# A change to a kernel

A Trainium2 kernel in Tile. Each change is traced through the code before it is run; then its result is given, and at the end why.

## The inputs

From the reference program:

~~~python
D_MODEL = 1024
BATCH = 1
SEQ = 2048
DEPTH = 2
N_A = DEPTH // 2
N_B = DEPTH - N_A
RET_HEADS = 4
RET_QK_DIM = D_MODEL // RET_HEADS
RET_V_DIM = 2 * RET_QK_DIM
RET_V_TOTAL = RET_HEADS * RET_V_DIM
RET_CHUNK = 128
A_IN_WIDTH = 2 * D_MODEL + 2 * RET_V_TOTAL
SWA_HEAD_DIM = 64
SWA_Q_HEADS = D_MODEL // SWA_HEAD_DIM
SWA_KV_HEADS = SWA_Q_HEADS // 8
SWA_GROUP = SWA_Q_HEADS // SWA_KV_HEADS
SWA_Q_WIDTH = SWA_Q_HEADS * SWA_HEAD_DIM
KV_WIDTH = SWA_KV_HEADS * SWA_HEAD_DIM
WINDOW = 128
BLOCK = 128
REL_BUCKETS = 32
REL_MAX_DIST = 128
EPS = 1e-6
kernel_name = "yoco_retention_swa_sink_hybrid"
_drawn_inputs = setup_inputs
def setup_inputs(seed: int = 0) -> dict:
    key = jax.random.key(seed)
    ks = jax.random.split(key, 13)
    def nrm(k, shape, scale):
        return jax.random.normal(k, shape, jnp.float32) * scale
    return {
        "x": nrm(ks[0], (BATCH, SEQ, D_MODEL), 1.0),
        "a_norm_g": 1.0 + nrm(ks[1], (N_A, D_MODEL), 0.02),
        "a_w_in": nrm(ks[2], (N_A, D_MODEL, A_IN_WIDTH), D_MODEL ** -0.5),
        "a_w_out": nrm(ks[3], (N_A, RET_V_TOTAL, D_MODEL), RET_V_TOTAL ** -0.5),
        "kv_norm_g": 1.0 + nrm(ks[4], (D_MODEL,), 0.02),
        "w_kv": nrm(ks[5], (D_MODEL, 2 * KV_WIDTH), D_MODEL ** -0.5),
        "k_norm_g": 1.0 + nrm(ks[6], (SWA_HEAD_DIM,), 0.02),
        "rel_bias": nrm(ks[7], (REL_BUCKETS, SWA_Q_HEADS), 0.5),
        "b_norm_g": 1.0 + nrm(ks[8], (N_B, D_MODEL), 0.02),
        "b_w_in": nrm(ks[9], (N_B, D_MODEL, 2 * SWA_Q_WIDTH), D_MODEL ** -0.5),
        "b_q_norm_g": 1.0 + nrm(ks[10], (N_B, SWA_HEAD_DIM), 0.02),
        "b_sinks": nrm(ks[11], (N_B, SWA_Q_HEADS), 1.0),
        "b_w_out": nrm(ks[12], (N_B, SWA_Q_WIDTH, D_MODEL), SWA_Q_WIDTH ** -0.5),
    }
def setup_inputs(seed=0):
    import zlib
    import numpy as np
    out = dict(_drawn_inputs(seed))
    spreads = {}
    factors = {'kv_norm_g': 8.0, 'k_norm_g': 8.0, 'b_norm_g': 8.0, 'b_q_norm_g': 8.0, 'b_sinks': 56.228}
    for name, (base, spread) in spreads.items():
        noise = np.random.default_rng([zlib.crc32(name.encode()), seed]).standard_normal(out[name].shape)
        drawn = base * np.exp(spread * noise) if base else spread * noise
        out[name] = __import__('jax').numpy.asarray(drawn.astype(out[name].dtype))
    for name, factor in factors.items():
        out[name] = (out[name] * factor).astype(out[name].dtype)
    return out
~~~

## The kernel

This version passes the check below.

~~~python
import math
from contextlib import ExitStack
import numpy as np
import concourse.bass as bass
import concourse.tile as tile
from concourse import mybir
from concourse.masks import make_identity
from concourse._compat import with_exitstack
F32 = mybir.dt.float32
F32R = mybir.dt.float32r
BF16 = mybir.dt.bfloat16
AF = mybir.ActivationFunctionType
ALU = mybir.AluOpType
AX = mybir.AxisListType
P = 128
D = 1024
KT = D // P
T = 512
MT = T // P
RH = 4
DK = 256
DV = 512
HD = 64
QH = 16
KVH = 2
GQ = QH // KVH
EPS = 1e-6
NBUCK = 32
WINDOW = 128
def drive(main, side, ratio):
    main_on = side_on = True
    while main_on or side_on:
        for _ in range(ratio):
            if main_on:
                main_on = next(main, "end") != "end"
        if side_on:
            side_on = next(side, "end") != "end"
@with_exitstack
def tile_yoco(ctx, tc, x, w_a, wo_a, w_kv, w_b, wo_b, ag, kvg, bg, kng, qng,
              relb, sinks, cos_t, sin_t, mask_t, vdec, epsd, onehot, out):
    nc = tc.nc
    S = x.shape[0]
    NG = S // T
    gamC = [float((1.0 - 2.0 ** (-5.0 - h)) ** 128) for h in range(RH)]
    dram = ctx.enter_context(tc.tile_pool(name="dram", bufs=1, space=bass.MemoryType.DRAM))
    const = ctx.enter_context(tc.tile_pool(name="const", bufs=1))
    xtp = ctx.enter_context(tc.tile_pool(name="xtp", bufs=1))
    wp = ctx.enter_context(tc.tile_pool(name="wp", bufs=3))
    x1p = ctx.enter_context(tc.tile_pool(name="x1p", bufs=MT))
    small = ctx.enter_context(tc.tile_pool(name="small", bufs=4))
    pp = ctx.enter_context(tc.tile_pool(name="pp", bufs=4, space=bass.MemoryType.PSUM))
    rr = ctx.enter_context(tc.tile_pool(name="rr", bufs=4, space=bass.MemoryType.PSUM))
    xmid = [dram.tile([P, D], F32, name=f"xmid{i}") for i in range(S // P)]
    ident = const.tile([P, P], F32, name="ident")
    make_identity(nc, ident)
    ident_r = const.tile([P, P], F32R, name="ident_r")
    nc.vector.tensor_copy(ident_r, ident)
    neghalf = const.tile([P, GQ], F32, name="neghalf")
    nc.vector.memset(neghalf, -0.5)
    def bank(name):
        return rr.tile([P, 512], F32, tag="rr", name=name)
    def rsqrt_mean(ss, n, width, name, eps=EPS):
        r = small.tile([P, width], F32, tag=f"r{width}", name=f"r_{name}")
        nc.gpsimd.tensor_scalar(r, ss, 1.0 / n, eps, op0=ALU.mult, op1=ALU.add)
        nc.gpsimd.tensor_tensor(r, r, neghalf[:, :width], op=ALU.pow)
        return r
    def wload(src, cols, name, kscale=None):
        kn = 1024 // cols
        raw = wp.tile([P, kn, cols], F32, tag="raw", name=f"raw_{name}")
        nc.sync.dma_start(raw, src)
        hi = wp.tile([P, kn, cols], F32R, tag="whi", name=f"whi_{name}")
        lo = wp.tile([P, kn, cols], F32R, tag="wlo", name=f"wlo_{name}")
        if kscale is None:
            nc.scalar.copy(hi, raw)
            nc.vector.tensor_tensor(lo, raw, hi.bitcast(F32), op=ALU.subtract)
        else:
            for k in range(kn):
                nc.scalar.mul(hi[:, k, :], raw[:, k, :], kscale[:, k : k + 1])
                nc.vector.scalar_tensor_tensor(
                    lo[:, k, :], raw[:, k, :], kscale[:, k : k + 1], hi[:, k, :].bitcast(F32),
                    op0=ALU.mult, op1=ALU.subtract)
        return hi, lo
    def proj(src, nk, xhi, xlo, feat, evac, name, kscale=None, cols=512):
        kn = 1024 // cols
        bk = [pp.tile([P, 512], F32, tag="pp", name=f"pp_{name}_{m}") for m in range(4)]
        for kp in range(nk // kn):
            hi, lo = wload(src[kp], cols, f"{name}_{kp}",
                           None if kscale is None else kscale[:, kp * kn : (kp + 1) * kn])
            for kk in range(kn):
                k = kp * kn + kk
                st, sp = k == 0, k == nk - 1
                for m in range(4):
                    sl = slice(m * P, (m + 1) * P)
                    o = bk[m][:, :cols]
                    if feat:
                        nc.tensor.matmul(o, hi[:, kk, sl], xhi[:, k, :], start=st, stop=False)
                        nc.tensor.matmul(o, hi[:, kk, sl], xlo[:, k, :], start=False, stop=False)
                        nc.tensor.matmul(o, lo[:, kk, sl], xhi[:, k, :], start=False, stop=sp)
                    else:
                        nc.tensor.matmul(o, xhi[:, k, sl], hi[:, kk, :], start=st, stop=False)
                        nc.tensor.matmul(o, xhi[:, k, sl], lo[:, kk, :], start=False, stop=False)
                        nc.tensor.matmul(o, xlo[:, k, sl], hi[:, kk, :], start=False, stop=sp)
            yield
        for m in range(4):
            evac(m, bk[m])
        yield
    def prep(rows, g, gb, name):
        xhi = xtp.tile([P, KT, T], F32R, tag="xhi", name=f"xhi_{name}")
        xlo = xtp.tile([P, KT, T], F32R, tag="xlo", name=f"xlo_{name}")
        for m in range(MT):
            xin = wp.tile([P, D], F32, tag="raw", name=f"xin_{name}_{m}")
            nc.sync.dma_start(xin, rows(m))
            junk = small.tile([P, D], BF16, tag="junk", bufs=1, name=f"jx_{name}_{m}")
            ss = small.tile([P, 1], F32, tag="ss1", name=f"ssx_{name}_{m}")
            nc.scalar.activation(junk, xin, AF.Square, accum_out=ss)
            r = rsqrt_mean(ss, D, 1, f"x_{name}_{m}")
            if gb is None:
                nc.vector.tensor_scalar_mul(xin, xin, r)
            else:
                nc.vector.scalar_tensor_tensor(xin, xin, r, gb, op0=ALU.mult, op1=ALU.mult)
            sl = slice(m * P, (m + 1) * P)
            for half in range(2):
                tp = bank(f"xt_{name}_{m}_{half}")
                for k in range(4):
                    kk = half * 4 + k
                    nc.tensor.transpose(tp[:, k * P : (k + 1) * P],
                                        xin[:, kk * P : (kk + 1) * P], ident)
                t3 = tp.rearrange("p (k t) -> p k t", k=4)
                ks = slice(half * 4, half * 4 + 4)
                nc.scalar.copy(xhi[:, ks, sl], t3)
                nc.vector.tensor_tensor(xlo[:, ks, sl], t3, xhi[:, ks, sl].bitcast(F32),
                                        op=ALU.subtract)
            yield
        return xhi, xlo
    def out_proj(src, ohi, olo, x1, dst, name):
        for half in range(2):
            hs = slice(half * 512, (half + 1) * 512)
            def evac(m, ps):
                nc.vector.tensor_tensor(x1[m][:, hs], x1[m][:, hs], ps, op=ALU.add)
                if dst is not None and half == 1:
                    nc.sync.dma_start(dst(m), x1[m])
            yield from proj(src[half], 4, ohi, olo, False, evac, f"{name}_{half}")
    def load_x1(rows, name):
        x1 = []
        for m in range(MT):
            t = x1p.tile([P, D], F32, tag="x1", name=f"x1_{name}_{m}")
            nc.sync.dma_start(t, rows(m))
            x1.append(t)
        return x1
    def phase_a(pa):
        cst = pa["const"]
        p1, p2, vp, gp = pa["p1"], pa["p2"], pa["v"], pa["g"]
        agb = cst.tile([P, D], F32, name="agb")
        nc.sync.dma_start(agb, ag.partition_broadcast(P))
        mask = cst.tile([P, P], F32, name="mask")
        nc.sync.dma_start(mask, mask_t)
        vd = cst.tile([P, RH], F32, name="vd")
        nc.sync.dma_start(vd, vdec)
        ep = cst.tile([P, RH], F32, name="ep")
        nc.sync.dma_start(ep, epsd)
        S32 = [cst.tile([P, 2, DV], F32, name=f"S{h}") for h in range(RH)]
        units = [(g, h) for g in range(NG) for h in range(RH)]
        nu = len(units)
        st = {}
        def main(u):
            g, h = units[u]
            n = f"a{u}"
            if h == 0:
                xt = yield from prep(lambda m: x[(g * MT + m) * P : (g * MT + m + 1) * P, :],
                                     g, agb, n)
                cs = p1.tile([P, T], F32, tag="cos", name=f"cos_{n}")
                sn = p1.tile([P, T], F32, tag="sin", name=f"sin_{n}")
                nc.sync.dma_start(cs, cos_t[:, g * T : (g + 1) * T])
                nc.sync.dma_start(sn, sin_t[:, g * T : (g + 1) * T])
                st["g"] = (xt, cs, sn)
            (xhi, xlo), cs, sn = st["g"]
            q = p2.tile([P, 2, T], F32, tag="q", name=f"q_{n}")
            k = p2.tile([P, 2, T], F32, tag="k", name=f"k_{n}")
            held = []
            def evac_qk(m, ps):
                held.append(ps)
                if m % 2:
                    dst = (q, k)[m // 2]
                    p_1, p_2 = held[m - 1], held[m]
                    t = [p2.tile([P, T], F32, tag="th", name=f"th_{n}_{m}_{i}") for i in range(2)]
                    nc.vector.tensor_tensor(dst[:, 0, :], p_1, cs, op=ALU.mult)
                    nc.vector.tensor_tensor(t[1], p_1, sn, op=ALU.mult)
                    nc.vector.tensor_tensor(t[0], p_2, sn, op=ALU.mult)
                    nc.vector.tensor_tensor(dst[:, 1, :], p_2, cs, op=ALU.mult)
                    nc.vector.tensor_tensor(dst[:, 0, :], dst[:, 0, :], t[0], op=ALU.subtract)
                    nc.vector.tensor_tensor(dst[:, 1, :], dst[:, 1, :], t[1], op=ALU.add)
            yield from proj(w_a[h, 0], KT, xhi, xlo, True, evac_qk, f"{n}qk")
            vhi, vlo, gate = [], [], []
            def evac_v(m, ps):
                a = vp.tile([P, DV], F32R, tag="vhi", name=f"vhi_{n}_{m}")
                b = vp.tile([P, DV], F32R, tag="vlo", name=f"vlo_{n}_{m}")
                nc.scalar.mul(a, ps, vd[:, h : h + 1])
                nc.vector.scalar_tensor_tensor(b, ps, vd[:, h : h + 1], a.bitcast(F32),
                                               op0=ALU.mult, op1=ALU.subtract)
                vhi.append(a)
                vlo.append(b)
            yield from proj(w_a[h, 1], KT, xhi, xlo, False, evac_v, f"{n}v")
            def evac_g(m, ps):
                a = gp.tile([P, DV], F32, tag="gate", name=f"gate_{n}_{m}")
                nc.scalar.activation(a, ps, AF.Silu)
                gate.append(a)
            yield from proj(w_a[h, 2], KT, xhi, xlo, False, evac_g, f"{n}g")
            st[u] = (q, k, vhi, vlo, gate)
        def ret(u):
            g, h = units[u]
            n = f"r{u}"
            q, k, vhi, vlo, gate = st.pop(u)
            if h == 0:
                st["x1"] = load_x1(lambda m: x[(g * MT + m) * P : (g * MT + m + 1) * P, :], n)
            ohi = p1.tile([P, 4, T], F32R, tag="ohi", name=f"ohi_{n}")
            olo = p1.tile([P, 4, T], F32R, tag="olo", name=f"olo_{n}")
            sp = bank(f"sc_{n}")
            for c in range(MT):
                sl = slice(c * P, (c + 1) * P)
                for d in range(2):
                    nc.tensor.matmul(sp[:, sl], k[:, d, sl], q[:, d, sl], start=d == 0, stop=d == 1)
            s = p1.tile([P, MT, P], F32, tag="s", name=f"s_{n}")
            nc.vector.tensor_tensor(s, sp.rearrange("p (c i) -> p c i", c=MT),
                                    mask.unsqueeze(1).to_broadcast([P, MT, P]), op=ALU.mult)
            shi = p1.tile([P, MT, P], F32R, tag="shi", name=f"shi_{n}")
            slo = p1.tile([P, MT, P], F32R, tag="slo", name=f"slo_{n}")
            nc.scalar.copy(shi, s)
            nc.vector.tensor_tensor(slo, s, shi.bitcast(F32), op=ALU.subtract)
            qhi = p1.tile([P, 2, T], F32R, tag="qhi", name=f"qhi_{n}")
            qlo = p1.tile([P, 2, T], F32R, tag="qlo", name=f"qlo_{n}")
            nc.scalar.copy(qhi, q)
            nc.vector.tensor_tensor(qlo, q, qhi.bitcast(F32), op=ALU.subtract)
            for c in range(MT):
                C = g * MT + c
                first, last = C == 0, C == NG * MT - 1
                sl = slice(c * P, (c + 1) * P)
                if c % 2 == 0 and not (C + 1 == NG * MT - 1 and False):
                    kp = bank(f"kt_{n}_{c}")
                    for cc in range(2):
                        for d in range(2):
                            nc.tensor.transpose(
                                kp[:, cc * DK + d * P : cc * DK + (d + 1) * P],
                                k[:, d, (c + cc) * P : (c + cc + 1) * P], ident)
                    khi = p2.tile([P, 2, DK], F32R, tag="khi", name=f"khi_{n}_{c}")
                    klo = p2.tile([P, 2, DK], F32R, tag="klo", name=f"klo_{n}_{c}")
                    k3 = kp.rearrange("p (c d) -> p c d", c=2)
                    nc.scalar.mul(khi, k3, gamC[h])
                    nc.vector.scalar_tensor_tensor(klo, k3, gamC[h], khi.bitcast(F32),
                                                   op0=ALU.mult, op1=ALU.subtract)
                dl = []
                if not last:
                    for d in range(2):
                        ps = bank(f"dl_{n}_{c}_{d}")
                        ds_ = slice(d * P, (d + 1) * P)
                        kh, kl = khi[:, c % 2, ds_], klo[:, c % 2, ds_]
                        nc.tensor.matmul(ps, kh, vhi[c], start=True, stop=False)
                        nc.tensor.matmul(ps, kh, vlo[c], start=False, stop=False)
                        nc.tensor.matmul(ps, kl, vhi[c], start=False, stop=True)
                        dl.append(ps)
                op = bank(f"o_{n}_{c}")
                if not first:
                    Shi, Slo = st["S", h]
                    for d in range(2):
                        nc.tensor.matmul(op, qhi[:, d, sl], Shi[:, d, :], start=d == 0, stop=False)
                        nc.tensor.matmul(op, qhi[:, d, sl], Slo[:, d, :], start=False, stop=False)
                        nc.tensor.matmul(op, qlo[:, d, sl], Shi[:, d, :], start=False, stop=False)
                nc.tensor.matmul(op, shi[:, c, :], vhi[c], start=first, stop=False)
                nc.tensor.matmul(op, shi[:, c, :], vlo[c], start=False, stop=False)
                nc.tensor.matmul(op, slo[:, c, :], vhi[c], start=False, stop=True)
                if not last:
                    for d in range(2):
                        if first:
                            nc.vector.tensor_copy(S32[h][:, d, :], dl[d])
                        else:
                            nc.vector.scalar_tensor_tensor(S32[h][:, d, :], S32[h][:, d, :],
                                                           gamC[h], dl[d], op0=ALU.mult, op1=ALU.add)
                    if c < MT - 1:
                        split_state(h, f"{n}_{c}")
                junk = small.tile([P, D], BF16, tag="junk", bufs=1, name=f"jo_{n}_{c}")
                ss = small.tile([P, 1], F32, tag="ss1", name=f"sso_{n}_{c}")
                nc.scalar.activation(junk[:, :DV], op, AF.Square, accum_out=ss)
                r = rsqrt_mean(ss, DV, 1, f"o_{n}_{c}", eps=ep[:, h : h + 1])
                og = gate[c]
                nc.vector.scalar_tensor_tensor(og, op, r, og, op0=ALU.mult, op1=ALU.mult)
                tp = bank(f"ot_{n}_{c}")
                for e in range(4):
                    nc.tensor.transpose(tp[:, e * P : (e + 1) * P], og[:, e * P : (e + 1) * P], ident)
                t3 = tp.rearrange("p (k t) -> p k t", k=4)
                nc.scalar.copy(ohi[:, :, sl], t3)
                nc.vector.tensor_tensor(olo[:, :, sl], t3, ohi[:, :, sl].bitcast(F32), op=ALU.subtract)
                yield
            if u + 1 < nu and (units[u + 1][0] > 0):
                split_state(units[u + 1][1], n)
            dst = None
            if h == RH - 1:
                dst = lambda m: xmid[g * MT + m]
            yield from out_proj(wo_a[h], ohi, olo, st["x1"], dst, f"ao{u}")
        def split_state(h, n):
            a = p1.tile([P, 2, DV], F32R, tag="Shi", name=f"Shi_{n}")
            b = p1.tile([P, 2, DV], F32R, tag="Slo", name=f"Slo_{n}")
            nc.scalar.copy(a, S32[h])
            nc.vector.tensor_tensor(b, S32[h], a.bitcast(F32), op=ALU.subtract)
            st["S", h] = (a, b)
        for _ in main(0):
            pass
        for u in range(nu):
            drive(main(u + 1) if u + 1 < nu else iter(()), ret(u), 2)
    def phase_b(pb):
        cst = pb["const"]
        p1, p2 = pb["p1"], pb["p2"]
        kvgs = cst.tile([P, KT], F32, name="kvgs")
        nc.sync.dma_start(kvgs, kvg)
        bgs = cst.tile([P, KT], F32, name="bgs")
        nc.sync.dma_start(bgs, bg)
        gq = cst.tile([P, HD], F32, name="gq")
        gk = cst.tile([P, HD], F32, name="gk")
        nc.sync.dma_start(gq, qng.partition_broadcast(P))
        nc.sync.dma_start(gk, kng.partition_broadcast(P))
        nc.vector.scalar_tensor_tensor(gk, gk, HD ** -0.5, gq, op0=ALU.mult, op1=ALU.mult)
        snk = cst.tile([P, QH], F32, name="snk")
        nc.sync.dma_start(snk, sinks.partition_broadcast(P))
        bias = cst.tile([P, QH, 2 * P], F32, name="bias")
        nc.sync.dma_start(bias, bass.AP(tensor=bdr.tensor, offset=bdr.offset + P - 1,
                                        ap=[[383, P], [P * 384, QH], [1, 2 * P]]))
        units = [(g, kv) for g in range(NG) for kv in range(KVH)]
        nu = len(units)
        st = {}
        def main(u):
            g, kv = units[u]
            n = f"b{u}"
            if kv == 0:
                st["xt"] = yield from prep(lambda m: xmid[g * MT + m], g, None, n)
                xhi, xlo = st["xt"]
                kst = p2.tile([P, KVH * 2, MT, P], F32R, tag="kst", name=f"kst_{n}")
                vst = p2.tile([P, MT, KVH * HD], F32, tag="vst", name=f"vst_{n}")
                st["kv", g] = (kst, vst)
                def evac_kv(m, ps):
                    sq = p1.tile([P, 512], F32, tag="sq", name=f"sqk_{n}_{m}")
                    nc.scalar.activation(sq[:, : KVH * HD], ps[:, : KVH * HD], AF.Square)
                    ss = small.tile([P, GQ], F32, tag="ss8", name=f"ssk_{n}_{m}")
                    nc.vector.tensor_reduce(ss[:, :KVH], sq[:, : KVH * HD].rearrange("p (h d) -> p h d", d=HD),
                                            axis=AX.X, op=ALU.add)
                    r = rsqrt_mean(ss[:, :KVH], HD, KVH, f"k_{n}_{m}")
                    kn = p1.tile([P, GQ, HD], F32, tag="qn", name=f"kn_{n}_{m}")[:, :KVH, :]
                    for v_ in range(KVH):
                        nc.vector.scalar_tensor_tensor(kn[:, v_, :], ps[:, v_ * HD : (v_ + 1) * HD],
                                                       r[:, v_ : v_ + 1], gk, op0=ALU.mult, op1=ALU.mult)
                    nc.scalar.copy(vst[:, m, :], ps[:, KVH * HD : 2 * KVH * HD])
                    kd = p1.tile([P, GQ, 2 * HD], F32R, tag="qs", name=f"kd_{n}_{m}")[:, : 2 * KVH, :].rearrange(
                        "p (a b) d -> p a b d", b=2)
                    nc.scalar.copy(kd[:, :, 0, 0:HD], kn)
                    nc.vector.tensor_tensor(kd[:, :, 1, 0:HD], kn, kd[:, :, 0, 0:HD].bitcast(F32),
                                            op=ALU.subtract)
                    nc.vector.tensor_copy(kd[:, :, :, HD : 2 * HD], kd[:, :, :, 0:HD].bitcast(F32))
                    tp = bank(f"ktp_{n}_{m}")
                    tr = tp.bitcast(F32R)
                    for j in range(4):
                        nc.tensor.transpose(tr[:, j * P : (j + 1) * P], kd[:, j // 2, j % 2, :], ident_r)
                    nc.vector.tensor_copy(kst[:, :, m, :], tp.rearrange("p (a t) -> p a t", a=4))
                yield from proj(w_kv, KT, xhi, xlo, False, evac_kv, f"{n}kv", kscale=kvgs, cols=256)
            xhi, xlo = st["xt"]
            qst = []
            def evac_q(m, ps):
                sq = p1.tile([P, 512], F32, tag="sq", name=f"sq_{n}_{m}")
                nc.scalar.activation(sq, ps, AF.Square)
                ss = small.tile([P, GQ], F32, tag="ss8", name=f"ssq_{n}_{m}")
                nc.vector.tensor_reduce(ss, sq.rearrange("p (h d) -> p h d", d=HD), axis=AX.X, op=ALU.add)
                r = rsqrt_mean(ss, HD, GQ, f"q_{n}_{m}")
                qn = p1.tile([P, GQ, HD], F32, tag="qn", name=f"qn_{n}_{m}")
                nc.vector.tensor_tensor(qn, ps.rearrange("p (h d) -> p h d", d=HD),
                                        r.unsqueeze(2).to_broadcast([P, GQ, HD]), op=ALU.mult)
                qs = p1.tile([P, GQ, 2 * HD], F32R, tag="qs", name=f"qs_{n}_{m}")
                nc.scalar.copy(qs[:, :, 0:HD], qn)
                nc.vector.tensor_tensor(qs[:, :, HD : 2 * HD], qn, qs[:, :, 0:HD].bitcast(F32),
                                        op=ALU.subtract)
                qT = p1.tile([P, GQ, P], F32R, tag="qst", bufs=7, name=f"qst_{n}_{m}")
                qst.append(qT)
                for half in range(2):
                    tp = bank(f"qtp_{n}_{m}_{half}")
                    tr = tp.bitcast(F32R)
                    for j in range(4):
                        nc.tensor.transpose(tr[:, j * P : (j + 1) * P], qs[:, half * 4 + j, :], ident_r)
                    dst = qT[:, half * 4 : half * 4 + 4, :]
                    t3 = tp.rearrange("p (a t) -> p a t", a=4)
                    if half:
                        nc.vector.tensor_copy(dst, t3)
                    else:
                        nc.scalar.copy(dst, t3)
            yield from proj(w_b[kv, 0], KT, xhi, xlo, False, evac_q, f"{n}q", kscale=bgs)
            st[u] = (qst, st["kv", g], st.get(("kv", g - 1)))
        def gates(u):
            n = f"b{u}"
            kv = units[u][1]
            xhi, xlo = st["xt"]
            gate = p1.tile([P, 4, T], F32, tag="gate", name=f"gate_{n}")
            st["gate", u] = gate
            def evac_g(m, ps):
                nc.scalar.activation(gate[:, m, :], ps, AF.Silu)
            yield from proj(w_b[kv, 1], KT, xhi, xlo, True, evac_g, f"{n}g", kscale=bgs)
        def attn(u):
            g, kv = units[u]
            n = f"t{u}"
            qst, cur, prev = st.pop(u)
            gate = st.pop(("gate", u))
            if kv == 0:
                st["x1"] = load_x1(lambda m: xmid[g * MT + m], n)
            ohi = p1.tile([P, 4, T], F32R, tag="ohi", name=f"ohi_{n}")
            olo = p1.tile([P, 4, T], F32R, tag="olo", name=f"olo_{n}")
            for m in range(MT):
                sl = slice(m * P, (m + 1) * P)
                b0 = 1 if g * MT + m == 0 else 0
                nb = 2 - b0
                w = nb * P
                if m:
                    runs = [(cur, m - 1, 2, 0)]
                elif b0:
                    runs = [(cur, 0, 1, 0)]
                else:
                    runs = [(prev, MT - 1, 1, 0), (cur, 0, 1, P)]
                mx = small.tile([P, GQ], F32, tag="mx", name=f"mx_{n}_{m}")
                nm = small.tile([P, GQ], F32, tag="nm", name=f"nm_{n}_{m}")
                es = small.tile([P, GQ], F32, tag="es", name=f"es_{n}_{m}")
                den = small.tile([P, GQ], F32, tag="den", name=f"den_{n}_{m}")
                snv = snk[:, kv * GQ : (kv + 1) * GQ]
                pT = {}
                for par in range(2):
                    pt = p1.tile([P, 4, 2 * P], F32, tag="P", bufs=2, name=f"P_{n}_{m}_{par}")
                    hs = slice(4 * par, 4 * par + 4)
                    for j in range(4):
                        h = 2 * j + par
                        if j % 2 == 0:
                            sp = bank(f"s_{n}_{m}_{h}")
                        o = sp[:, (j % 2) * 256 : (j % 2) * 256 + w]
                        for (kt, _), kb, kn, c0 in runs:
                            for hl in range(2):
                                nc.tensor.matmul(o[:, c0 : c0 + kn * P], qst[m][:, h, :],
                                                 kt[:, kv * 2 + hl, kb : kb + kn, :],
                                                 start=hl == 0, stop=hl == 1)
                        nc.vector.tensor_tensor_reduce(
                            out=pt[:, j, :w], in0=o, in1=bias[:, kv * GQ + h, b0 * P :],
                            scale=1.0, scalar=snv[:, h : h + 1],
                            op0=ALU.add, op1=ALU.max, accum_out=mx[:, 4 * par + j : 4 * par + j + 1])
                    nc.vector.tensor_scalar_mul(nm[:, hs], mx[:, hs], -1.0)
                    for j in range(4):
                        c = 4 * par + j
                        nc.scalar.activation(pt[:, j, :w], pt[:, j, :w], AF.Exp,
                                             bias=nm[:, c : c + 1], accum_out=den[:, c : c + 1])
                    sn = snv.rearrange("p (j t) -> p t j", t=2)[:, par, :]
                    nc.vector.tensor_tensor(es[:, hs], sn, mx[:, hs], op=ALU.subtract)
                    nc.scalar.activation(es[:, hs], es[:, hs], AF.Exp)
                    nc.vector.tensor_tensor(den[:, hs], den[:, hs], es[:, hs], op=ALU.add)
                    nc.vector.reciprocal(den[:, hs], den[:, hs])
                    for j in range(4):
                        c = 4 * par + j
                        nc.vector.tensor_scalar_mul(pt[:, j, :w], pt[:, j, :w], den[:, c : c + 1])
                    for b in range(nb):
                        tp = bank(f"pT_{n}_{m}_{b}_{par}")
                        for j in range(4):
                            nc.tensor.transpose(tp[:, j * P : (j + 1) * P],
                                                pt[:, j, b * P : (b + 1) * P], ident)
                        t = p2.tile([P, 512], F32, tag=f"pT{par}", name=f"pTs_{n}_{m}_{b}_{par}")
                        if b:
                            nc.vector.tensor_copy(t, tp)
                        else:
                            nc.scalar.copy(t, tp)
                        pT[b, par] = t
                    yield
                op = bank(f"o_{n}_{m}")
                for b in range(nb):
                    blk = m - 1 + b0 + b
                    vv = (cur if blk >= 0 else prev)[1][:, blk % MT, kv * HD : (kv + 1) * HD]
                    for par in range(2):
                        nc.tensor.matmul(op[par * HD : (par + 1) * HD, :], vv, pT[b, par],
                                         start=b == 0, stop=b == nb - 1)
                og = p1.tile([P, 4, P], F32, tag="og", name=f"og_{n}_{m}")
                nc.vector.tensor_tensor(og, op.rearrange("p (a t) -> p a t", a=4), gate[:, :, sl],
                                        op=ALU.mult)
                nc.scalar.copy(ohi[:, :, sl], og)
                nc.vector.tensor_tensor(olo[:, :, sl], og, ohi[:, :, sl].bitcast(F32), op=ALU.subtract)
                yield
            if u + 1 < nu:
                while next(st["main"], "end") != "end":
                    pass
                yield from gates(u + 1)
            dst = None
            if kv == KVH - 1:
                dst = lambda m: out[(g * MT + m) * P : (g * MT + m + 1) * P, :]
            yield from out_proj(wo_b[kv], ohi, olo, st["x1"], dst, f"bo{u}")
        for _ in main(0):
            pass
        for _ in gates(0):
            pass
        for u in range(nu):
            st["main"] = main(u + 1) if u + 1 < nu else iter(())
            drive(st["main"], attn(u), 1)
    with tc.tile_pool(name="setup", bufs=1) as sp_:
        oh = sp_.tile([NBUCK + 1, 384], F32, name="oh")
        nc.scalar.dma_start(oh, onehot)
        rb = sp_.tile([NBUCK + 1, QH], F32, name="rb")
        nc.vector.memset(rb, 1.0)
        nc.scalar.dma_start(rb[:NBUCK, :], relb)
        bp = bank("biasp")
        nc.tensor.matmul(bp[:QH, :384], rb, oh, start=True, stop=True)
        bsb = sp_.tile([QH, 384], F32, name="bsb")
        nc.vector.tensor_copy(bsb, bp[:QH, :384])
        bdr = dram.tile([QH, P, 384], F32, name="bdr")
        nc.scalar.dma_start(bdr, bsb.unsqueeze(1).to_broadcast([QH, P, 384]))
    with ExitStack() as es:
        mk = lambda name, bufs: es.enter_context(tc.tile_pool(name=name, bufs=bufs))
        phase_a(dict(const=mk("ca", 1), p1=mk("a1", 1), p2=mk("a2", 2), v=mk("av", 5), g=mk("ag", 4)))
    with ExitStack() as es:
        mk = lambda name, bufs: es.enter_context(tc.tile_pool(name=name, bufs=bufs))
        phase_b(dict(const=mk("cb", 1), p1=mk("b1", 1), p2=mk("b2", 2)))
def _xpos(seq):
    f = np.float32
    lin = np.arange(128, dtype=f) * (f(1) / f(127))
    lin[-1] = 1
    angle = (f(1) / np.power(10000.0, lin.astype(float)).astype(f)).astype(f)
    ph = (np.arange(seq, dtype=f)[:, None] * angle).astype(f).astype(float)
    return (np.ascontiguousarray(np.cos(ph).T.astype(f)), np.ascontiguousarray(np.sin(ph).T.astype(f)))
def _onehot():
    f = np.float32
    oh = np.zeros((NBUCK + 1, 384), f)
    for xx in range(384):
        dist = 255 - xx
        if not 0 <= dist < WINDOW:
            oh[NBUCK, xx] = -1e30
            continue
        me = NBUCK // 2
        if dist < me:
            b = dist
        else:
            v = np.log(f(dist) / f(me)) / f(math.log(128 / me)) * f(NBUCK - me)
            b = min(me + int(v), NBUCK - 1)
        oh[b, xx] = 1.0
    return oh
def _tiles(w):
    k, c = w.shape
    kn = 1024 // c
    return w.reshape(k // (kn * 128), kn, 128, c).transpose(0, 2, 1, 3)
def _layout(inputs):
    g = {k: np.asarray(v) for k, v in inputs.items()}
    seq = g["x"].shape[1]
    w = g["a_w_in"][0]
    a = []
    for h in range(RH):
        cols = []
        for base in (h * DK, D + h * DK):
            cols += [np.arange(base, base + DK, 2), np.arange(base + 1, base + DK, 2)]
        a.append([_tiles(w[:, np.concatenate(cols)]),
                  _tiles(w[:, 2 * D + h * DV : 2 * D + (h + 1) * DV]),
                  _tiles(w[:, 4 * D + h * DV : 4 * D + (h + 1) * DV])])
    wo = g["a_w_out"][0]
    bw, bo = g["b_w_in"][0], g["b_w_out"][0]
    h_ = np.arange(RH)
    gam = 1.0 - 2.0 ** (-5.0 - h_)
    idx = np.arange(128)[:, None] + 1.0
    cos, sin = _xpos(seq)
    arr = {
        "x": g["x"][0],
        "w_a": np.array(a),
        "wo_a": np.array([[_tiles(wo[h * 512 : (h + 1) * 512, c * 512 : (c + 1) * 512]) for c in range(2)]
                          for h in range(RH)]),
        "w_kv": _tiles(g["w_kv"]),
        "w_b": np.array([[_tiles(bw[:, s * D + kv * 512 : s * D + (kv + 1) * 512]) for s in range(2)]
                         for kv in range(KVH)]),
        "wo_b": np.array([[_tiles(bo[kv * 512 : (kv + 1) * 512, c * 512 : (c + 1) * 512]) for c in range(2)]
                          for kv in range(KVH)]),
        "ag": g["a_norm_g"][0],
        "kvg": g["kv_norm_g"].reshape(KT, P).T,
        "bg": g["b_norm_g"][0].reshape(KT, P).T,
        "kng": g["k_norm_g"],
        "qng": g["b_q_norm_g"][0],
        "relb": g["rel_bias"],
        "sinks": g["b_sinks"][0],
        "cos_t": cos,
        "sin_t": sin,
        "mask_t": np.triu(np.ones((128, 128), np.float32)),
        "vdec": (gam[None, :] ** -idx * DK ** -0.5).astype(np.float32),
        "epsd": (EPS * gam[None, :] ** (-2 * idx)).astype(np.float32),
        "onehot": _onehot(),
    }
    return {k: np.ascontiguousarray(v) for k, v in arr.items()}
def kernel(**inputs):
    import concourse.bacc as _bacc
    from concourse.bass_utils import run_bass_kernel_spmd as _run
    arrays = _layout(inputs)
    nc = _bacc.Bacc("TRN2", target_bir_lowering=False, num_devices=1)
    args = [nc.dram_tensor(f"in_{k}", v.shape, mybir.dt.from_np(v.dtype), kind="ExternalInput").ap()
            for k, v in arrays.items()]
    o = nc.dram_tensor("out_y", arrays["x"].shape, F32, kind="ExternalOutput").ap()
    with tile.TileContext(nc) as tc:
        tile_yoco(tc, *args, o)
    r = _run(nc, [{f"in_{k}": v for k, v in arrays.items()}], core_ids=[0])
    return r.results[0]["out_y"][None]
~~~

## The check

Each version is built for the chip and then run in the instruction-level simulator with its race detector on. The run must end, and the outputs must be finite and agree with the reference within bounds. A version can fail by a data race, a semaphore race, a deadlock, NaN or inf, wrong values, a read of memory that it has not written, or a refusal by the build. The simulator fills memory that was never written with NaN and refuses most reads of bytes that still belong to an earlier tile. Tile gives a tile its slot at its first write; tiles of one tag take their slots in the order in which the code first writes them, while other ready work may be reordered; a deadlock over slots is found when the kernel is built.

## Change 1, to the kernel above

~~~diff
--- before.py
+++ after.py
@@ -25,6 +25,7 @@
 KVH = 2
 GQ = QH // KVH
 EPS = 1e-6
+RB, WB, PB = 3, 2, 2
 NBUCK = 32
 WINDOW = 128
 def drive(main, side, ratio):
@@ -66,10 +67,10 @@
         return r
     def wload(src, cols, name, kscale=None):
         kn = 1024 // cols
-        raw = wp.tile([P, kn, cols], F32, tag="raw", name=f"raw_{name}")
+        raw = wp.tile([P, kn, cols], F32, tag="raw", bufs=RB, name=f"raw_{name}")
         nc.sync.dma_start(raw, src)
-        hi = wp.tile([P, kn, cols], F32R, tag="whi", name=f"whi_{name}")
-        lo = wp.tile([P, kn, cols], F32R, tag="wlo", name=f"wlo_{name}")
+        hi = wp.tile([P, kn, cols], F32R, tag="whi", bufs=WB, name=f"whi_{name}")
+        lo = wp.tile([P, kn, cols], F32R, tag="wlo", bufs=WB, name=f"wlo_{name}")
         if kscale is None:
             nc.scalar.copy(hi, raw)
             nc.vector.tensor_tensor(lo, raw, hi.bitcast(F32), op=ALU.subtract)
@@ -108,7 +109,7 @@
         xhi = xtp.tile([P, KT, T], F32R, tag="xhi", name=f"xhi_{name}")
         xlo = xtp.tile([P, KT, T], F32R, tag="xlo", name=f"xlo_{name}")
         for m in range(MT):
-            xin = wp.tile([P, D], F32, tag="raw", name=f"xin_{name}_{m}")
+            xin = wp.tile([P, D], F32, tag="raw", bufs=RB, name=f"xin_{name}_{m}")
             nc.sync.dma_start(xin, rows(m))
             junk = small.tile([P, D], BF16, tag="junk", bufs=1, name=f"jx_{name}_{m}")
             ss = small.tile([P, 1], F32, tag="ss1", name=f"ssx_{name}_{m}")
@@ -335,13 +336,14 @@
                 vst = p2.tile([P, MT, KVH * HD], F32, tag="vst", name=f"vst_{n}")
                 st["kv", g] = (kst, vst)
                 def evac_kv(m, ps):
-                    sq = p1.tile([P, 512], F32, tag="sq", name=f"sqk_{n}_{m}")
+                    sq = p1.tile([P, 512], F32, tag="qn", name=f"sqk_{n}_{m}")
                     nc.scalar.activation(sq[:, : KVH * HD], ps[:, : KVH * HD], AF.Square)
                     ss = small.tile([P, GQ], F32, tag="ss8", name=f"ssk_{n}_{m}")
                     nc.vector.tensor_reduce(ss[:, :KVH], sq[:, : KVH * HD].rearrange("p (h d) -> p h d", d=HD),
                                             axis=AX.X, op=ALU.add)
                     r = rsqrt_mean(ss[:, :KVH], HD, KVH, f"k_{n}_{m}")
-                    kn = p1.tile([P, GQ, HD], F32, tag="qn", name=f"kn_{n}_{m}")[:, :KVH, :]
+                    kn = p1.tile([P, 512], F32, tag="qn", name=f"kn_{n}_{m}")[
+                        :, : KVH * HD].rearrange("p (h d) -> p h d", d=HD)
                     for v_ in range(KVH):
                         nc.vector.scalar_tensor_tensor(kn[:, v_, :], ps[:, v_ * HD : (v_ + 1) * HD],
                                                        r[:, v_ : v_ + 1], gk, op0=ALU.mult, op1=ALU.mult)
@@ -361,12 +363,13 @@
             xhi, xlo = st["xt"]
             qst = []
             def evac_q(m, ps):
-                sq = p1.tile([P, 512], F32, tag="sq", name=f"sq_{n}_{m}")
+                sq = p1.tile([P, 512], F32, tag="qn", name=f"sq_{n}_{m}")
                 nc.scalar.activation(sq, ps, AF.Square)
                 ss = small.tile([P, GQ], F32, tag="ss8", name=f"ssq_{n}_{m}")
                 nc.vector.tensor_reduce(ss, sq.rearrange("p (h d) -> p h d", d=HD), axis=AX.X, op=ALU.add)
                 r = rsqrt_mean(ss, HD, GQ, f"q_{n}_{m}")
-                qn = p1.tile([P, GQ, HD], F32, tag="qn", name=f"qn_{n}_{m}")
+                qn = p1.tile([P, 512], F32, tag="qn", name=f"qn_{n}_{m}").rearrange(
+                    "p (h d) -> p h d", d=HD)
                 nc.vector.tensor_tensor(qn, ps.rearrange("p (h d) -> p h d", d=HD),
                                         r.unsqueeze(2).to_broadcast([P, GQ, HD]), op=ALU.mult)
                 qs = p1.tile([P, GQ, 2 * HD], F32R, tag="qs", name=f"qs_{n}_{m}")
@@ -392,7 +395,7 @@
             n = f"b{u}"
             kv = units[u][1]
             xhi, xlo = st["xt"]
-            gate = p1.tile([P, 4, T], F32, tag="gate", name=f"gate_{n}")
+            gate = p2.tile([P, 4, T], F32, tag="gate", name=f"gate_{n}")
             st["gate", u] = gate
             def evac_g(m, ps):
                 nc.scalar.activation(gate[:, m, :], ps, AF.Silu)
@@ -424,7 +427,7 @@
                 snv = snk[:, kv * GQ : (kv + 1) * GQ]
                 pT = {}
                 for par in range(2):
-                    pt = p1.tile([P, 4, 2 * P], F32, tag="P", bufs=2, name=f"P_{n}_{m}_{par}")
+                    pt = p1.tile([P, 4, 2 * P], F32, tag="P", bufs=PB, name=f"P_{n}_{m}_{par}")
                     hs = slice(4 * par, 4 * par + 4)
                     for j in range(4):
                         h = 2 * j + par
@@ -478,21 +481,27 @@
                 nc.scalar.copy(ohi[:, :, sl], og)
                 nc.vector.tensor_tensor(olo[:, :, sl], og, ohi[:, :, sl].bitcast(F32), op=ALU.subtract)
                 yield
-            if u + 1 < nu:
-                while next(st["main"], "end") != "end":
-                    pass
-                yield from gates(u + 1)
+            st["o", u] = (ohi, olo, st["x1"])
+        def out_b(u):
+            g, kv = units[u]
             dst = None
             if kv == KVH - 1:
                 dst = lambda m: out[(g * MT + m) * P : (g * MT + m + 1) * P, :]
-            yield from out_proj(wo_b[kv], ohi, olo, st["x1"], dst, f"bo{u}")
+            yield from out_proj(wo_b[kv], *st.pop(("o", u)), dst, f"bo{u}")
+        def filler(u):
+            if u > 0:
+                yield from out_b(u - 1)
+            if u + 1 < nu:
+                yield from main(u + 1)
+                yield from gates(u + 1)
         for _ in main(0):
             pass
         for _ in gates(0):
             pass
         for u in range(nu):
-            st["main"] = main(u + 1) if u + 1 < nu else iter(())
-            drive(st["main"], attn(u), 1)
+            drive(filler(u), attn(u), 1)
+        for _ in out_b(nu - 1):
+            pass
     with tc.tile_pool(name="setup", bufs=1) as sp_:
         oh = sp_.tile([NBUCK + 1, 384], F32, name="oh")
         nc.scalar.dma_start(oh, onehot)
~~~

### Trace

1. Hunks, in order.
 - New constants `RB, WB, PB = 3, 2, 2`.
 - `wload`: `raw` takes `bufs=RB` (3, the pool's count); `whi` and `wlo` take `bufs=WB`, down from 3 slots to 2. `wload` serves phase A as well as phase B.
 - `prep`: `xin`, tag `raw`, 3 slots.
 - `evac_kv` and `evac_q`: `sq` moves into tag `qn` (p1, 1 slot), and `kn`/`qn` become [P, 512] tiles with a rearranged view.
 - `gates`: `gate` moves from p1 (1 slot) to p2 (2 slots).
 - `pt`: `bufs=PB`, still 2.
 - Phase B driver: the output projection becomes `out_b(u)`, run inside `filler(u + 1)` beside `attn(u + 1)`; `st["o", u]` carries `ohi`, `olo`, `x1`.

2. Space. `whi` and `wlo` each lose one slot of 1024*4 = 4 KiB per partition, so 8 KiB goes in both phases. In phase B, `sq` frees 2 KiB and `gate` adds 8 KiB. The net is a reduction, so the pools still fit.

3. Tag `qn` with one slot. Does `qn` wait on something that waits on `qn`? `sq` is written by the Square, then read by `tensor_reduce(ss, sq...)`, and that is its last reader. `qn` is first written from `ps` and `r`, after that reduce. The chain is linear: `sq(m)`, `qn(m)`, `sq(m+1)`. The view `[:, : KVH * HD].rearrange("p (h d) -> p h d", d=HD)` is [P, 2, 64], the shape that `kn[:, v_, :]` and the copy into `kd[:, :, 0, 0:HD]` need. Closed by the reduce preceding the multiply.

4. `gate` in p2. `gate(u+1)` is written by `evac_g` in `filler(u)`, while `attn(u)` reads `gate(u)`. Two slots hold both, and `gate(u-1)` had its last reader in `attn(u-1)`. Nothing is overwritten early.

5. Phase B `ohi` (p1, 1 slot). `filler(u)` spends steps 1-3 on half 0 and 4-6 on half 1 of `out_b(u-1)`. `attn(u)` writes `ohi(u)` in its step 3, before half 1's reads in code order. Can half 1 run first? It needs `raw`, `whi`, `wlo`, `pp`, `ohi(u-1)` and the old `x1`, and `attn(u)` takes no slot from `wp` or `pp`. So the copy into `ohi(u)` waits while half 1, being ready work, goes ahead. `load_x1` in `attn(u)` waits in the same way for the old `x1`; `out_b(u-1)` holds the old list, taken from `st["o", u-1]`, so overwriting `st["x1"]` does no harm. No cycle here.

6. Now two weight slots in phase A, where `main(u+1)` and `ret(u)` both call `proj`, share `whi`/`wlo`, and share `pp` with 4 banks. One `proj` holds all 4 `pp` banks from its first matmul to its `evac`. Steps for `drive(main(1), ret(0), 2)`:
 - `main(1)`, h = 1, no `prep`: each `proj` has nk = 8, kn = 2, so 4 weight steps and one evac step. qk is steps 1-5, v is 6-10, g is 11-15.
 - `ret(0)`: one yield per chunk, steps 1-4. Then `out_proj` with nk = 4: step 5 is half 0 kp 0, step 6 is kp 1, step 7 its evac.

7. Iterations by hand, two steps of main and then one of ret.
 - Iteration 1: qk kp 0, kp 1; chunk 0.
 - Iteration 4: main 7, 8 (v kp 1, kp 2); chunk 3.
 - Iteration 5: main 9 (v kp 3), main 10 (v evac); ret 5, out half 0 kp 0.
 - Iteration 6: main 11 (g kp 0), main 12 (g kp 1); ret 6, out half 0 kp 1.
 - Iteration 7: main 13, 14 (g kp 2, kp 3); ret 7, out half 0 evac.

8. `pp` order over these steps: v's four banks, released by `evac_v`; then out half 0's four (first written at ret 5); then g's four (first written at main 11). Since one tag's tiles are first written in code order, out half 0 takes all four banks. g's first matmul needs a bank back, which requires `evac` at ret 7, and that reads the sum completed by out kp 1 (`sp = k == nk - 1`, k = 3).

9. `whi` order: out kp 0, g kp 0, g kp 1, out kp 1. `hi` is written by `nc.scalar.copy(hi, raw)`, which needs only `raw` and a slot, not a `pp` bank. With 2 slots:
 - out kp 0 takes one; its matmuls run, since `pp` is granted, and the slot comes back.
 - g kp 0 and g kp 1 take both slots. Their readers are g's matmuls, which have no `pp` bank.
 - out kp 1's `hi` is next in the tag and finds no slot.

10. Can reordering free it? out kp 1's copy may not pass g kp 0 or g kp 1 in tag `whi`, and g's bank may not pass out half 0 in tag `pp`. Hence: out kp 1 waits for a `whi` slot; that slot waits for g's matmuls; they wait for `pp`; `pp` waits for out half 0's evac; the evac waits for out kp 1. The cycle is closed. `wlo` has the same shape.

11. Does this count contradict the passing code? There `whi` has 3 slots: g kp 0 and g kp 1 hold two, out kp 1 takes the third, the evac runs, and g gets its banks. The third slot is exactly what kept the cycle open. `raw` does not matter: its tiles are freed once `hi` and `lo` are made.

12. Weighing. The phase B restructuring in steps 3-5 closes. The phase A cycle arises already at u = 0, from slot counts and code order alone, independent of timing, so the build should find it before any run. The forecast is a deadlock over the `whi`/`wlo` and `pp` slots.

Verdict before the run: it deadlocks (chance of passing: 4 in 100).

### Result

The version deadlocked.

~~~text
DeadlockException: Deadlock detected!
Tile cos_a4_3052 (needed by I-3054, InstDMACopy from kernel.py::174) is waiting for a slot of tag 'cos' of pool 'a1' (bufs=1); all of that tag's slots are held by cos_a0_239.
Tile sin_a4_3053 (needed by I-3055, InstDMACopy from kernel.py::175) is waiting for a slot of tag 'sin' of pool 'a1' (bufs=1); all of that tag's slots are held by sin_a0_240.
Tile x1_r4_0_3761 (needed by I-3762, InstDMACopy from kernel.py::148) is waiting for a slot of tag 'x1' of pool 'x1p' (bufs=4); all of that tag's slots are held by x1_r0_0_723, x1_r0_1_725, x1_r0_2_727, x1_r0_3_729.
Tile pp_a1g_0_1162 (needed by I-1172, InstMatmult from kernel.py::101) is waiting for a slot of tag 'pp' of pool 'pp' (bufs=4); all of that tag's slots are held by pp_ao0_0_0_1128, pp_ao0_0_1_1129, pp_ao0_0_2_1130, pp_ao0_0_3_1131.
Tile whi_ao0_0_1_1228 (needed by I-1230, InstTensorCopy from kernel.py::75) is waiting for a slot of tag 'whi' of pool 'wp' (bufs=2); all of that tag's slots are held by whi_a1g_0_1168, whi_a1g_1_1198.
Tile raw_ao0_1_0_1332 (needed by I-1333, InstDMACopy from kernel.py::71) is waiting for a slot of tag 'raw' of pool 'wp' (bufs=3); all of that tag's slots are held by raw_a1g_2_1256, raw_a1g_3_1286, raw_ao0_0_1_1226.
If the tiles on a line above must be live at the same time, raise bufs= for their tag or give some of them another tag.
  line 601, in kernel: with tile.TileContext(nc) as tc:
~~~

## Trying a fix

Step 10 found it: `whi_ao0_0_1` finds `bufs=2` held by `whi_a1g_0` and `whi_a1g_1`, while `pp_a1g_0` waits on four `pp_ao0_0_*` banks. `WB` can supply a third weight slot. By size, that needs space elsewhere in phase B; `raw`, released within its own step, can give it.

~~~diff
--- before.py
+++ after.py
@@ -26,5 +26,5 @@
 GQ = QH // KVH
 EPS = 1e-6
-RB, WB, PB = 3, 2, 2
+RB, WB, PB = 2, 3, 2
 NBUCK = 32
 WINDOW = 128
~~~

Three `whi` and `wlo` slots restore the count that passed in phase A. Keeping `RB` at 3 would bring phase B to about 213,800 bytes per partition, above about 212,800; `RB` 2 gives about 209,700, below phase A's passing 211,680. A weight's `raw` tile is freed once `hi` and `lo` are made, and out kp 1's `raw` comes before those of g kp 2 and g kp 3, so two slots should add no cycle here. The remaining risk is the untested phase B overlap, where `ohi` and `x1` wait for `out_b`; its waits appear to close. Chance of passing: 86 in 100.

The patched version passed the check.

The run confirms that three `whi`/`wlo` slots with two `raw` slots build and pass; the patched version was not run on a chip. The patch cures the fault and keeps phase B's overlap, but gives up the lowered `WB` and one `raw` slot of prefetch. No run shows that `RB` had to drop, since the byte totals are counts and `WB` 3 was not tried alone. Running phase A's `out_proj` after `drive` is another place to mend.

## Why change 1 failed

The order rule comes with the check: tiles of one tag take slots in the order of their first writes in the code. A slot comes back only after its tile's last access. A `proj` that still lacks `pp` banks can therefore hold weight slots that the bank holder's next step needs. Before the change the third `whi`/`wlo` slot let that step through. The `raw`, `x1`, `cos` and `sin` lines of the message are likely consequences.

On a chip. The build stops while the instructions are being ordered, so no program exists and nothing reaches a chip.

The trace in hindsight. The forecast was right, and steps 8 to 10 decided it. Recounted: v is main steps 6 to 10, g starts at 11, and ret 5 to 7 are out half 0, so the order of step 9 holds.

That `wlo` has the same shape is not shown by the message, which lists only `whi`; it follows from `wload` writing both.

The first result does not settle the phase B doubts of steps 3 to 5. The patched version does for this check, with three weight slots and two `raw` slots, since its one edit leaves the phase B driver, `gate` and `qn` alone.

To carry over. When the slot count of a weight tag is lowered, or calls of `proj` are newly interleaved, list the first writes of that tag across all interleaved generators, and check that a `proj` waiting for `pp` banks cannot hold every weight slot that the bank holder still needs.
